# A change to a kernel

A Trainium2 kernel in raw Bass for eight cores. Each change is traced through the code before it is run; then its result is given, and at the end why.

## The inputs

From the reference program:

~~~python
D_MODEL = 2048
BATCH = 2
SEQ = 4096
DEPTH = 4
PLE_DIM = 256
ATTN_WIDTH = D_MODEL // 2
POOL_WIDTH = D_MODEL - ATTN_WIDTH
HEAD_DIM = 64
N_HEADS = ATTN_WIDTH // HEAD_DIM
N_KV_HEADS = max(1, N_HEADS // 8)
KV_GROUP = N_HEADS // N_KV_HEADS
WINDOW = 128
BLOCK = WINDOW
POOL_WINDOWS = (2, 4, 8, 16)
N_POOL_GROUPS = len(POOL_WINDOWS)
POOL_GROUP_DIM = POOL_WIDTH // N_POOL_GROUPS
REL_BUCKETS = 32
REL_MAX_DIST = 128
LN_EPS = 1e-5
DEEPNORM_ALPHA = (2.0 * DEPTH) ** 0.25
DEEPNORM_BETA = (8.0 * DEPTH) ** -0.25
Q_COLS = N_HEADS * HEAD_DIM
KV_COLS = N_KV_HEADS * HEAD_DIM
SPLIT_SIZES = (Q_COLS, KV_COLS, KV_COLS, ATTN_WIDTH, POOL_WIDTH, POOL_WIDTH)
SPLIT_POINTS = tuple(int(c) for c in np.cumsum(SPLIT_SIZES)[:-1])
IN_COLS = int(sum(SPLIT_SIZES))
def setup_inputs(seed: int = 0) -> dict:
    key = jax.random.key(seed)
    ks = jax.random.split(key, 14)
    f32 = jnp.float32
    x = jax.random.normal(ks[0], (BATCH, SEQ, D_MODEL), f32)
    p = jax.random.normal(ks[1], (DEPTH, BATCH, SEQ, PLE_DIM), f32)
    w_in = jax.random.normal(ks[2], (DEPTH, D_MODEL, IN_COLS), f32) * D_MODEL ** -0.5
    b_in = jax.random.normal(ks[3], (DEPTH, IN_COLS), f32) * 0.02
    w_out = jax.random.normal(ks[4], (DEPTH, D_MODEL, D_MODEL), f32) * (D_MODEL ** -0.5 * DEEPNORM_BETA)
    attn_sinks = jax.random.normal(ks[5], (DEPTH, N_HEADS), f32) * 0.5
    rel_bias = jax.random.normal(ks[6], (REL_BUCKETS, N_HEADS), f32) * 0.1
    w_pool = jax.random.normal(ks[7], (DEPTH, N_POOL_GROUPS, POOL_GROUP_DIM, POOL_GROUP_DIM), f32) * POOL_GROUP_DIM ** -0.5
    pool_scale = 1.0 + 0.1 * jax.random.normal(ks[8], (DEPTH, POOL_WIDTH), f32)
    w_ple = jax.random.normal(ks[9], (DEPTH, PLE_DIM, D_MODEL), f32) * PLE_DIM ** -0.5
    w_gate_ple = jax.random.normal(ks[10], (DEPTH, D_MODEL, D_MODEL), f32) * D_MODEL ** -0.5
    ln_gain = 1.0 + 0.02 * jax.random.normal(ks[11], (DEPTH, D_MODEL), f32)
    ln_bias = 0.02 * jax.random.normal(ks[12], (DEPTH, D_MODEL), f32)
    return {"x": x, "p": p, "w_in": w_in, "b_in": b_in, "w_out": w_out,
            "attn_sinks": attn_sinks, "rel_bias": rel_bias, "w_pool": w_pool,
            "pool_scale": pool_scale, "w_ple": w_ple, "w_gate_ple": w_gate_ple,
            "ln_gain": ln_gain, "ln_bias": ln_bias}
~~~

## The kernel

This version passes the check below. Parts that the changes do not touch are left out, as marked.

~~~python
import math
from contextlib import ExitStack
import numpy as np
import concourse.bass as bass
import concourse.mybir as mybir
from concourse.bass_utils import run_bass_kernel_spmd
F32 = mybir.dt.float32
BF16 = mybir.dt.bfloat16
U8 = mybir.dt.uint8
I32 = mybir.dt.int32
AF = mybir.ActivationFunctionType
ALU = mybir.AluOpType
AX = mybir.AxisListType
ESZ = {F32: 4, BF16: 2, U8: 1, I32: 4}
D = 2048
DC = 16
DEPTH = 4
B, S = 2, 4096
NCORES = 8
CHUNK = 1024
HALO = 512
T = CHUNK + HALO
NBLK = T // 128
KEEP = (NBLK - 1) * 128
ALPHA = (2.0 * DEPTH) ** 0.25
LN_EPS = 1e-5
SPLIT = 7
POOL_WINDOWS = (2, 4, 8, 16)
BIG = 1e30
NA = 34
CHUNK_AT = {"k": 0, "v": 1, "q": 2, "ga": 10, "u": 18, "gp": 26}
C_Q, C_K, C_GA, C_U, C_GP, C_PS, C_GAIN, C_BIAS, NCOL = 0, 8, 9, 17, 25, 33, 41, 57, 73
NSLOT = 5
ARENA_BYTES = 211456
class Arena:
    def __init__(self, tensor, size):
        self.t = tensor
        self.size = size
        self.top = 0
    def alloc(self, nbytes):
        off = (self.top + 31) // 32 * 32
        self.top = off + nbytes
        assert self.top <= self.size, ("SBUF arena overflow", self.top, self.size)
        return off
    def view(self, off, shape, dtype):
        n = int(np.prod(shape)) * ESZ[dtype]
        v = self.t[:, off:off + n].bitcast(dtype)
        if len(shape) == 1:
            return v
        names = "abcde"[:len(shape)]
        pat = "p (" + " ".join(names) + ") -> p " + " ".join(names)
        kw = {names[i]: shape[i] for i in range(len(shape) - 1)}
        return v.rearrange(pat, **kw)
    def new(self, shape, dtype):
        n = int(np.prod(shape)) * ESZ[dtype]
        off = self.alloc(n)
        return self.view(off, shape, dtype)
class Signal:
    def __init__(self, nc, stack, name, keys):
        self.sem = stack.enter_context(nc.semaphore(name))
        self.at = {k: i + 1 for i, k in enumerate(keys)}
        self.n = 0
    def __getitem__(self, key):
        return self.sem, self.at[key]
    def up(self, key):
        self.n += 1
        assert self.at[key] == self.n, key
        return self.sem, 1
class Landing:
    def __init__(self, nc, stack, name):
        self.sem = stack.enter_context(nc.semaphore(name))
        self.n = 0
    def up(self):
        self.n += 1
        return self.sem, 16
    def nth(self, n):
        return self.sem, 16 * n
ADD_AT = 3
NROOT = 15
class Slot:
    def __init__(self, kind, idx):
        self.kind, self.idx = kind, idx
        self.map = []
        self.square, self.add, self.part, self.root = [], [], [], []
        self.score, self.turn, self.value = [], [], []
class Pass:
    def __init__(self, l, half):
        self.l, self.half = l, half
        self.b0, self.b1 = (l + 1, SPLIT) if half == "A" else (SPLIT, NBLK)
        self.nb = self.b1 - self.b0
        self.cross = self.nb == 5 and l > 0
        self.ringed = not self.cross and self.nb > 4
        self.deep = 3 if self.cross else 2
        self.N = 128 * self.nb
        self.hal = 128 if half == "A" else 0
        self.wide = self.hal + self.N
        self.x0 = 128 * (self.b0 - 1)
        self.key0 = 0 if half == "A" else 1
        self.edge = 128 * (4 - self.b0) if half == "A" else None
        self.subs = [(j, i) for j in range(8) for i in range(self.nb)]
        seq = [("k", 0), ("v", 0), ("q", 0)]
        for j in range(4):
            a = "u" if j % 2 == 0 else "gp"
            ab = (j, j + 1) if j % 2 == 0 else (j - 1, j)
            seq += [(a, ab[0]), ("ga", j), ("g", 2 * j), (a, ab[1]), ("q", j + 1), ("g", 2 * j + 1)]
        seq += [("u", 4), ("ga", 4), ("g", 8), ("q", 5), ("u", 5), ("g", 9), ("ga", 5), ("gp", 4), ("q", 6), ("g", 10), ("gp", 5),
                ("ga", 6), ("g", 11), ("q", 7), ("u", 6), ("g", 12), ("ga", 7), ("u", 7), ("g", 13), ("gp", 6), ("g", 14),
                ("gp", 7), ("g", 15)]
        self.slots = [Slot(*k) for k in seq]
        last = len(seq) - 1
        at_slot = {(s.kind, s.idx): n for n, s in enumerate(self.slots)}
        for jb, with_chunk in enumerate([("ga", 1), ("q", 2), ("ga", 3), ("q", 4), ("q", 6), ("ga", 6)]):
            self.slots[at_slot[with_chunk]].map.append(jb)
        self.slots[-1].map = [6, 7]
        for d in range(16):
            self.slots[2 + d].square.append(d)
            self.slots[ADD_AT + d].add.append(d)
        for k in range(3):
            at = (19, 24, 30)[k]
            self.slots[at].part.append(k)
            for i in range(4):
                self.slots[at + i].root += [(k, 4 * i + m) for m in range(4) if 4 * i + m < NROOT]
        self.late = []
        at = 2
        for n, (j, i) in enumerate(self.subs):
            if self.nb > 5:
                at = n + 3 - (n > 10) - (n > 33)
            else:
                at = max(at + 1, at_slot["q", j] + 1, 3 + n * 42 // (len(self.subs) - 1))
            assert at > at_slot["q", j] and at + 3 > at_slot["ga", j]
            self.slots[at].score.append(n)
            self.slots[min(at + 2, last)].turn.append(n)
            to = at + (4 if self.cross else 3)
            (self.slots[to].value if to <= last else self.late).append(n)
def pool_steps(p):
    return [2 + 2 * (pg + 2) + (2 if p.half == "A" else 0) - (0 if p.half == "A" else 1) for pg in range(4)]
def splits(n):
    return [(a, min(a + 512, n)) for a in range(0, n, 512)]
def build_program(n_layers):
    L = n_layers
    assert L == DEPTH
    nc = bass.Bass("TRN2", target_bir_lowering=False)
    def dram(name, shape, kind="ExternalInput"):
        return nc.dram_tensor(name, list(shape), F32, kind=kind).ap()
    xT_d = dram("xT", [DC, 128, T])
    pT_d = dram("pT", [L, 128, 2, T])
    wA_d = dram("wA", [L, NA, 128, 2048])
    wP_d = dram("wP", [L, 4, 128, 512])
    wG_d = dram("wG", [L, DC, 128, 2048])
    wO_d = dram("wO", [L, DC, 128, 2048])
    wE_d = dram("wE", [L, DC, 128, 256])
    cols_d = dram("cols", [128, L * NCOL])
    sink_d = dram("sink", [128, L * 16])
    vbias_d = dram("vbias", [128, L * 128])
    bias_d = dram("bias", [128, 16 * 256])
    mask_d = dram("mask", [128, 256])
    flag_d = dram("flag", [128, 8])
    invc_d = dram("invc", [128, 64])
    ident_d = dram("ident", [128, 128])
    out_d = dram("outT", [DC, 128, CHUNK], kind="ExternalOutput")
    stack = ExitStack()
    arena_t = stack.enter_context(nc.sbuf_tensor("arena", [128, ARENA_BYTES], U8))
    psum_t = stack.enter_context(nc.psum_tensor("psum", [128, 8, 512], F32))
    A = Arena(arena_t, ARENA_BYTES)
    x_off = A.alloc(DC * KEEP * 4)
    X = A.view(x_off, [DC, KEEP], F32)
    rxh = A.alloc(24576)
    rab = A.alloc(24576)
    ET = A.new([16, 256], BF16)
    KT = A.new([2, 7 * 128], BF16)
    VT = A.new([7, 2, 128], BF16)
    WS = A.new([NSLOT, 2048], BF16)
    Q_off = A.alloc(2 * 1280)
    SC = A.new([2, 2, 257], F32)
    PR = A.new([2, 2, 256], BF16)
    PTT = A.new([2, 2, 256], BF16)
    gt_off = A.alloc(4 * 2560)
    u_off = A.alloc(2624)
    t_off = A.alloc(2 * 1344)
    pt_off = A.alloc(2560)
    WE = A.new([2, 256], BF16)
    WP = A.new([512], BF16)
    COLS = A.new([L, NCOL], F32)
    HALF = A.new([L, 24], F32)
    SINK = A.new([L, 8, 2], F32)
    VB = A.new([2, 128], F32)
    FLAG = A.new([8], F32)
    NEGF = A.new([1], F32)
    INVC = A.new([4, 16], F32)
    IDF = A.new([128], F32)
    IDENT = A.new([128], BF16)
    ONEF = A.new([128], F32)
    ONE = A.new([2], BF16)
    NEGM = A.new([2, 2], F32)
    SUM = A.new([2, 2], F32)
    REC = A.new([2, 2], F32)
    UC = A.new([8, 16], F32)
    ST = A.new([16], F32)
    VAR, TMP, RS, MR = (A.new([8], F32) for _ in range(4))
    def ring(s):
        return psum_t[:, 2 * s:2 * s + 2, :].rearrange("p a b -> p (a b)")
    score_bank = psum_t[:, 4, :]
    spare_banks = [psum_t[:, 5 - k:7 - k, :].rearrange("p a b -> p (a b)") for k in range(2)]
    turn_bank = psum_t[:, 6, 0:256].bitcast(BF16).rearrange("p (a b) -> p a b", a=2)
    stat_bank = psum_t[:, 6, :]
    sums_bank = psum_t[:, 5, :].rearrange("p (a b) -> p a b", a=2)
    value_bank = psum_t[:, 7, :]
    passes = [Pass(l, h) for l in range(L) for h in "AB"]
    first, final = passes[0], passes[-1]
    no = {p: i for i, p in enumerate(passes)}
    def prev(p):
        return passes[no[p] - 1] if no[p] else None
    def xh(p, dc, a, b):
        if p is first:
            return A.view(x_off, [DC, KEEP * 2], BF16)[:, dc, KEEP * 2 - p.wide + a:KEEP * 2 - p.wide + b]
        return A.view(rxh, [DC, p.wide], BF16)[:, dc, a:b]
    def ab(p, j):
        return A.view(rab, [DC, p.N], BF16)[:, j, :]
    def big_tile(p, k):
        if p is first:
            return A.view(gt_off + k * 3072 if k < 3 else rxh, [768], F32)
        return A.view(gt_off + k * 2560, [p.N], F32)
    def gate_a(p, j):
        return big_tile(p, j % 2)
    def th_tile(p):
        return big_tile(p, 2)
    def gate_p(p, jb):
        return big_tile(p, 3 if jb < 7 else 0)
    def q_tile(p, j):
        if p is first:
            return A.view(rxh + 3072 + (j % 2) * 1536, [768], BF16)
        return A.view(Q_off + (j % 2) * 1280, [p.N], BF16)
    def u_tile(p):
        return A.view(rxh + 6144 if p is first else u_off, [16 + p.N], F32)
    def t_tile(p, k):
        if p is first:
            return A.view(rxh + 9312 + k * 1600, [400], F32)
        return A.view(t_off + k * 1344, [336], F32)
    def p_tile(p):
        return A.view(rxh + 12544 if p is first else pt_off, [2, p.N], BF16)
    def y_tile(k, dch):
        return A.view(gt_off + k * 2560, [2, final.N], BF16)[:, dch % 2, :]
    def diag_tile(k):
        return A.view(gt_off + 5120 + k * 2560, [final.N], F32)
    def sums(q, k):
        if q is first:
            return A.view((rxh, rab)[k] + 20480, [6, 128], F32)
        if q is final:
            return A.view((gt_off + 5120, rab + 20480)[k], [q.nb, 128], F32)
        return X[:, 5 * k:5 * k + q.nb, 0:128]
    def squares(q, d):
        if q is first:
            return [(0, 4, A.view(rxh + 23552, [4, 128], BF16)), (4, 6, A.view(rab + 23552, [2, 128], BF16))]
        at = 128 * (d % 2)
        return [(0, q.nb, A.view(x_off, [DC, KEEP * 2], BF16)[:, 10:10 + q.nb, at:at + 128])]
    def root_tile(q, k, n):
        if q is first:
            return A.view((rxh, rab)[k] + 23552, [2, 128], F32)[:, 0:n, :]
        return X[:, 10 + 2 * k:10 + 2 * k + n, 0:128]
    def blocks(v):
        return v.rearrange("p (a b) -> p a b", b=128)
    def stat_parts(q):
        return [(a, min(a + 2, q.nb)) for a in range(0, q.nb, 2)]
    def diff_tile(p, j):
        return ab(p, 8 + (j + 2 if j < 6 else j))
    def edge_table(p):
        return A.view(rxh + 20480 if p is first else rab + 23552, [2, 256], BF16)
    def xrow(p, d):
        return X[:, d, p.x0:p.x0 + p.N]
    chunks, through = [], []
    for p in passes:
        for s in p.slots:
            chunks.append((p, s.kind, s.idx))
            through.append((p, s.kind, s.idx))
            if s.kind == "g" and p.ringed:
                through.append((p, "e", s.idx))
            through += [(p, "map", jb) for jb in s.map if jb == 6 or p.ringed and jb < 7]
        for d in range(DC):
            chunks.append((p, "o", d))
# ... lines 280 to 283 left out
    def bank(key):
        return ring(through_no[key] % 2) if key in through_no else spare_banks[1 if key[0].ringed else 0]
    def sig(name, keys):
        return Signal(nc, stack, name, list(keys))
# ... lines 288 to 293 left out
    sub_no = {k: i for i, k in enumerate(of_subs)}
    crossed = [(p, n) for p, n in of_subs if p.cross]
    straight = [(p, n) for p, n in of_subs if not p.cross]
    two_heads = [(p, n, hd) for p, n in of_subs for hd in range(2)]
    edges = [(p, n) for p, n in of_subs if p.half == "A" and p.b0 + p.subs[n][1] == 4]
    def normed_at(d):
        return [0, 1] if d == 0 else [d + 1] if d < DC - 1 else []
    def copied_at(q, d):
        if q is first and d in (13, 14):
            return [13, 14] if d == 14 else []
        return normed_at(d - 1) if d else []
    chunk_mm = sig("chunk_mm", chunks)
    ple_mm = sig("ple_mm", rows)
    map_mm = sig("map_mm", [(p, jb) for p in passes for jb in range(8)])
# ... lines 308 to 336 left out
    prob_out = sig("prob_out", two_heads)
# ... lines 338 to 356 left out
    NCONST = 6
    def last_sub(p):
        return p, len(p.subs) - 1
    def turned(key):
        if not key[0].cross:
            return turn_out[key]
        k = key[1] % 3
        return turn_in[k].nth(1 + [x for x in crossed if x[1] % 3 == k].index(key))
    def prob_tile(p, n):
        k = n % p.deep
        return PR[:, k] if k < 2 else A.view(rab + 21504, [2, 256], BF16)
    def turned_tile(p, n):
        k = n % p.deep
        return PTT[:, k] if k < 2 else A.view(rab + 20480, [2, 256], BF16)
    def values_through(p, n):
        if n >= p.deep:
            return value_mm[p, n - p.deep]
        return value_mm[last_sub(prev(p))] if prev(p) is not None else None
    def spare_users(p):
        order = []
        for s in p.slots:
            order += [("e", s.idx)] if s.kind == "g" and not p.ringed else []
            order += [("map", jb) for jb in s.map if jb == 7 or jb < 6 and not p.ringed]
            order += [("sum", k) for k in s.part if prev(p) is not None and k < len(stat_parts(prev(p)))]
        return order
    def sub_before(p, n, k=1):
        i = sub_no[p, n] - k
        return of_subs[i] if i >= 0 else None
    def pe_program(pe):
        def free_bank(key):
# ... lines 387 to 390 left out
            if kind == "k":
                pe.wait_ge(*k_out[p, 1])
            elif kind == "v":
                pe.wait_ge(*v_out[p])
            elif kind == "q":
                pe.wait_ge(*q_out[p, idx])
            elif kind == "u":
                pe.wait_ge(*u_out[p, idx])
            elif kind in ("ga", "gp"):
                pe.wait_ge(*gate_in[p, kind, idx])
            elif kind == "g":
                pe.wait_ge(*th_out[p, kind, idx])
            elif kind == "e":
                pe.wait_ge(*ple_sum[p, idx])
            elif kind == "map":
                pe.wait_ge(*b_out[p, idx])
            elif kind == "o":
                pe.wait_ge(*y_out[p, idx])
            else:
                pe.wait_ge(*spread_out[kind])
        def weights(key):
            n = chunk_no[key]
            pe.wait_ge(*w_in[n % NSLOT].nth(n // NSLOT + 1))
            return WS[:, n % NSLOT, :].rearrange("p (a b) -> p a b", a=DC)
        def wide_chunk(p, key, a, b):
            free_bank(key)
            W = weights(key)
            out = bank(key)
            if key[1] == "k" and no[p] >= 2:
                pe.wait_ge(*xh_out[p, DC - 1])
            for dc in range(DC):
                if key[1] == "k" and no[p] < 2 and dc % 2 == 0:
                    pe.wait_ge(*xh_in[p, dc // 2].nth(1))
                for c, d in splits(b - a):
                    mm = pe.matmul(out[:, c:d], lhsT=W[:, dc, :], rhs=xh(p, dc, a + c, a + d), start=(dc == 0), stop=(dc == DC - 1))
            mm.then_inc(*chunk_mm.up(key))
        def v_chunk(p):
            key = (p, "v", 0)
            free_bank(key)
            W = weights(key)
            out = bank(key)
            for i in range(p.wide // 128):
                for dc in range(DC):
                    mm = pe.matmul(out[:, i * 128:(i + 1) * 128], lhsT=xh(p, dc, i * 128, (i + 1) * 128), rhs=W[:, dc, :],
                                   start=(dc == 0), stop=(dc == DC - 1))
            mm.then_inc(*chunk_mm.up(key))
        def out_chunk(p, d):
            key = (p, "o", d)
            free_bank(key)
            W = weights(key)
            out = bank(key)
            order = [8, 9, 10, 11, 12, 13, 0, 1, 2, 3, 4, 5, 6, 14, 15, 7]
            for k, c in enumerate(order):
                if d == 0:
# ... lines 445 to 448 left out
                    if c == 0:
                        pe.wait_ge(*a_out[p, 7 * p.nb - 1])
                    if c == 7:
                        for n in p.late:
                            values(p, n)
                        pe.wait_ge(*a_out[last_sub(p)])
                for a, b in splits(p.N):
                    mm = pe.matmul(out[:, a:b], lhsT=W[:, c, :], rhs=ab(p, c)[:, a:b], start=(k == 0), stop=(k == DC - 1))
            mm.then_inc(*chunk_mm.up(key))
        def free_spare(p, user):
            users = spare_users(p)
            n = users.index(user)
            kind, k = users[n - 1]
            if n == 0:
                if no[p]:
                    pe.wait_ge(*b_out[prev(p), 7])
                    if not prev(p).cross:
                        pe.wait_ge(*turn_out[last_sub(prev(p))])
            elif kind == "e":
                pe.wait_ge(*ple_sum[p, k])
            elif kind == "map":
                pe.wait_ge(*b_out[p, k])
            else:
                pe.wait_ge(*root_step[prev(p), k, 1])
        def ple(p, d):
# ... lines 474 to 482 left out
            W = WE[:, n % 2, :].rearrange("p (a b) -> p a b", a=2)
# ... lines 484 to 487 left out
        def pool_map(p, jb):
            pg = jb // 2
            W = WP.rearrange("p (a b) -> p a b", a=2)
# ... lines 491 to 504 left out
        def scores(p, n):
# ... lines 506 to 511 left out
            if sub_before(p, n) is not None:
                pe.wait_ge(*score_in[sub_before(p, n) + (1,)])
            if n == 0 and no[p]:
                pe.wait_ge(*b_out[prev(p), 7])
            pe.matmul(score_bank, lhsT=q_tile(p, j)[:, i * 128:(i + 1) * 128], rhs=KT[:, :, i * 128:(i + 2) * 128], start=True,
                      stop=True).then_inc(*score_mm.up((p, n)))
        def turns(p, n):
            P = prob_tile(p, n)
            pe.wait_ge(*prob_out[p, n, 1])
            if n:
                pe.wait_ge(*turn_out[p, n - 1])
            elif prev(p) is not None:
                pe.wait_ge(*b_out[prev(p), 7])
            for hd in range(2):
                for kc in range(2):
                    cols = slice(kc * 128, (kc + 1) * 128)
                    mm = pe.transpose(out=turn_bank[:, hd, cols], in_=P[:, hd, cols], identity=IDENT)
            mm.then_inc(*turn_mm.up((p, n)))
        def values(p, n):
            j, i = p.subs[n]
            PT = turned_tile(p, n)
# ... lines 533 to 539 left out
            for kc in range(2):
                for hd in range(2):
                    mm = pe.matmul(value_bank[:, 0:128], lhsT=VT[:, i + kc, hd, :], rhs=PT[:, hd, kc * 128:(kc + 1) * 128],
                                   start=(kc == 0 and hd == 0), stop=(kc == 1 and hd == 1))
            mm.then_inc(*value_mm.up((p, n)))
        def stats(d):
            pe.wait_ge(*y_sq[d])
            if d == 0:
                pe.wait_ge(*b_out[final, 7])
            for k in range(2):
                for i in range(final.nb):
                    mm = pe.matmul(stat_bank[:, k * final.nb + i:k * final.nb + i + 1], lhsT=y_tile(k, d)[:, i * 128:(i + 1) * 128],
                                   rhs=ONE[:, 0:1], start=(d == 0 and k == 0 and i == 0), stop=(d == DC - 1), skip_group_check=True)
            mm.then_inc(*stat_mm.up(d))
        def spread(k):
            key = (final, ("r", "mr")[k], 0)
            free_bank(key)
            pe.wait_ge(*stat_step[14 + k])
            for a, b in splits(final.N):
                mm = pe.matmul(bank(key)[:, a:b], lhsT=ONEF, rhs=diag_tile(k)[:, a:b], start=True, stop=True)
            mm.then_inc(*spread_mm.up(key[1]))
        def sum_up(q, k):
            a, b = stat_parts(q)[k]
            if k == 0:
                pe.wait_ge(*row_sum[q, DC - 1, 1])
            free_spare(passes[no[q] + 1], ("sum", k))
            for i in range(2):
                mm = pe.matmul(sums_bank[:, i, 0:128 * (b - a)], lhsT=ONEF, rhs=sums(q, i)[:, a:b, :], start=True, stop=True)
            mm.then_inc(*sums_mm.up((q, k)))
        pe.wait_ge(*init["ident"])
        for p in passes:
            q = prev(p)
            for s in p.slots:
                if s.kind == "v":
                    v_chunk(p)
                elif s.kind == "k":
                    wide_chunk(p, (p, "k", 0), 0, p.wide)
                elif s.kind == "u":
                    wide_chunk(p, (p, "u", s.idx), max(p.hal - 16, 0), p.wide)
                else:
# ... lines 580 to 582 left out
                if s.kind == "g":
                    ple(p, s.idx)
                if not p.cross:
                    for n in s.turn:
                        turns(p, n)
# ... lines 588 to 591 left out
                for k in s.part:
                    if q is not None and k < len(stat_parts(q)):
                        sum_up(q, k)
            for d in range(DC):
                out_chunk(p, d)
                if p is final and d:
                    stats(d - 1)
        stats(DC - 1)
        spread(0)
        spread(1)
    def act_program(act):
        def col(p, k):
            return COLS[:, p.l, k:k + 1]
        def gate(p, kind, idx):
            key = (p, kind, idx)
            n = th_no[key]
            tile = gate_a(p, idx) if kind == "ga" else gate_p(p, idx)
            act.wait_ge(*chunk_mm[key])
            if kind == "ga" and idx > 1:
                act.wait_ge(*a_out[p, (idx - 1) * p.nb - 1])
            if kind == "gp" and 0 < idx < 7:
                act.wait_ge(*b_out[p, idx - 1])
            if kind == "gp" and idx == 7:
                act.wait_ge(*a_out[p, 7 * p.nb - 1])
            act.activation(out=tile, in_=bank(key)[:, 0:p.N], func=AF.Identity,
                           bias=col(p, (C_GA if kind == "ga" else C_GP) + idx)).then_inc(*gate_in.up(key))
# ... lines 618 to 621 left out
        def tanh(p, d):
            key = (p, "g", d)
            act.wait_ge(*chunk_mm[key])
            act.wait_ge(*th_done[th_users[th_no[key] - 1]])
            act.activation(out=th_tile(p), in_=bank(key)[:, 0:p.N], func=AF.Tanh, scale=0.5).then_inc(*th_out.up(key))
        def spread(k):
            name = ("r", "mr")[k]
            act.wait_ge(*spread_mm[name])
            act.activation(out=sums(final, 1 - k), in_=blocks(bank((final, name, 0))[:, 0:final.N]), func=AF.Copy).then_inc(*spread_out.up(name))
        def square(q, d):
            bufs = 1 if q is first else 2
            act.wait_ge(*y_out[q, d])
            if d >= bufs:
                act.wait_ge(*row_sum[q, d - bufs, 1])
            for a, b, place in squares(q, d):
                done = act.activation(out=place, in_=blocks(xrow(q, d))[:, a:b, :], func=AF.Square)
            done.then_inc(*row_sq.up((q, d)))
        def ln_final(q, d):
            act.wait_ge(*ln_sub[q, d])
            act.activation(out=xrow(q, d), in_=xrow(q, d), func=AF.Identity, bias=col(q, C_BIAS + d),
                           scale=col(q, C_GAIN + d)).then_inc(*ln_out.up((q, d)))
        act.wait_ge(*const_in.nth(NCONST))
        act.wait_ge(*init["half2"])
        for p in passes:
            q = prev(p)
            for s in p.slots:
                key = (p, s.kind, s.idx)
                if s.kind == "k":
                    act.wait_ge(*chunk_mm[key])
                    if p.half == "B":
                        act.wait_ge(*carry[q, "k"])
                    elif q is not None:
                        act.wait_ge(*score_mm[last_sub(q)])
                    elif no[p] == 0:
                        act.wait_ge(*init["zero"])
                    for hd in range(2):
                        half = slice(64 * hd, 64 * hd + 64)
                        act.activation(out=KT[half, hd, p.key0 * 128:p.key0 * 128 + p.wide], in_=bank(key)[half, 0:p.wide], func=AF.Identity,
                                       bias=COLS[half, p.l, C_K:C_K + 1]).then_inc(*k_out.up((p, hd)))
                elif s.kind == "q":
                    act.wait_ge(*chunk_mm[key])
                    if s.idx > 1:
                        act.wait_ge(*score_mm[p, (s.idx - 1) * p.nb - 1])
                    act.activation(out=q_tile(p, s.idx), in_=bank(key)[:, 0:p.N], func=AF.Identity,
                                   bias=col(p, C_Q + s.idx)).then_inc(*q_out.up((p, s.idx)))
                elif s.kind == "u":
                    act.wait_ge(*chunk_mm[key])
                    if s.idx:
                        act.wait_ge(*pool_step[p, s.idx - 1, pool_steps(p)[(s.idx - 1) // 2] - 1])
                    h = 0 if p.half == "A" else 16
                    act.activation(out=u_tile(p)[:, h:], in_=bank(key)[:, 0:16 - h + p.N], func=AF.Identity,
                                   bias=col(p, C_U + s.idx)).then_inc(*u_out.up((p, s.idx)))
                elif s.kind == "g":
                    tanh(p, s.idx)
                elif s.kind in ("ga", "gp"):
                    gate(p, s.kind, s.idx)
                for n in s.turn if not p.cross else []:
                    act.wait_ge(*turn_mm[p, n])
                    if values_through(p, n) is not None:
# ... lines 681 to 705 left out
    def dve_program(dve):
        def gate(p, kind, idx):
            key = (p, kind, idx)
            tile = gate_a(p, idx) if kind == "ga" else gate_p(p, idx)
            dve.wait_ge(*th_out[key])
            dve.scalar_tensor_tensor(out=tile, in0=th_tile(p), scalar=1.0, in1=tile, op0=ALU.add, op1=ALU.mult).then_inc(*th_done.up(key))
        def residual(p, d):
# ... lines 713 to 715 left out
            dve.scalar_tensor_tensor(out=th, in0=th, scalar=1.0, in1=bank((p, "e", d))[:, 0:p.N], op0=ALU.add,
                                     op1=ALU.mult).then_inc(*ple_sum.up((p, d)))
            if no[p] < 2 and d % 4 == 0:
                dve.wait_ge(*x_in[p, d // 4].nth(1))
            if no[p] >= 2:
# ... lines 721 to 724 left out
        def pool_mix(p, jb):
            key = (p, "map", jb)
            dve.wait_ge(*th_done[p, "gp", jb])
            dve.wait_ge(*map_mm[p, max(jb, 7) if jb >= 6 else jb])
            dve.scalar_tensor_tensor(out=ab(p, 8 + jb), in0=bank(key)[:, 0:p.N], scalar=HALF[:, p.l, 16 + jb:17 + jb],
                                     in1=gate_p(p, jb), op0=ALU.mult, op1=ALU.mult).then_inc(*b_out.up((p, jb)))
        def pooling(p, j, h):
# ... lines 732 to 735 left out
            H = p.N // 2
            def up():
                pooled.append(len(pooled))
                return pool_step.up((p, j, pooled[-1]))
            def done():
                return pool_step[p, j, pooled[-1]]
# ... lines 742 to 760 left out
            dve.scalar_tensor_tensor(out=out[:, h * H:(h + 1) * H], in0=src[:, 0:H], scalar=1.0 / w, in1=u[:, base:base + H],
                                     op0=ALU.mult, op1=ALU.subtract).then_inc(*up())
            if p.half == "A" and 0 <= p.edge - h * H < H:
                c = p.edge - h * H
                fix = t_tile(p, (pg + 1) % 2)[:, 0:16]
# ... lines 766 to 789 left out
        def score_norm(p, n):
            k = sub_no[p, n] % 2
            dve.wait_ge(*prob_exp[p, n, 1])
            dve.reciprocal(out=REC[:, k, :], in_=SUM[:, k, :]).then_inc(*prob_rec.up((p, n)))
            dve.wait_ge(*prob_rec[p, n])
            if n >= p.deep:
                dve.wait_ge(*(turned((p, n - p.deep)) if p.cross else turn_mm[p, n - p.deep]))
            elif prev(p) is not None:
                dve.wait_ge(*value_mm[last_sub(prev(p))])
            for hd in range(2):
                dve.tensor_scalar(out=prob_tile(p, n)[:, hd, :], in0=SC[:, k, hd, 0:256], scalar1=REC[:, k, hd:hd + 1], scalar2=None,
                                  op0=ALU.mult).then_inc(*prob_out.up((p, n, hd)))
        def attended(p, n):
            j, i = p.subs[n]
            cols = slice(i * 128, (i + 1) * 128)
            dve.wait_ge(*value_mm[p, n])
            dve.wait_ge(*th_done[p, "ga", j])
            dve.scalar_tensor_tensor(out=ab(p, j)[:, cols], in0=value_bank[:, 0:128], scalar=0.5, in1=gate_a(p, j)[:, cols],
                                     op0=ALU.mult, op1=ALU.mult).then_inc(*a_out.up((p, n)))
        def statistics():
            nb = final.nb
            def up(k):
                return stat_step.up(k)
            def need(k):
                dve.wait_ge(*stat_step[k])
            mean, var, r, tmp, mr = ST[:, 0:nb], VAR[:, 0:nb], RS[:, 0:nb], TMP[:, 0:nb], MR[:, 0:nb]
            dve.wait_ge(*stat_mm[DC - 1])
            dve.tensor_scalar(out=ST[:, 0:2 * nb], in0=stat_bank[:, 0:2 * nb], scalar1=1.0 / D, scalar2=None, op0=ALU.mult).then_inc(*up(0))
            need(0)
            dve.tensor_tensor(out=tmp, in0=mean, in1=mean, op=ALU.mult).then_inc(*up(1))
            need(1)
            dve.scalar_tensor_tensor(out=var, in0=ST[:, nb:2 * nb], scalar=4.0 * LN_EPS, in1=tmp, op0=ALU.add, op1=ALU.subtract).then_inc(*up(2))
            need(2)
            dve.tensor_scalar(out=r.bitcast(I32), in0=var.bitcast(I32), scalar1=-0.5, scalar2=float(0x5f3759df), op0=ALU.mult,
# ... lines 824 to 833 left out
        def diagonals():
            nb = final.nb
            dve.wait_ge(*stat_step[13])
            for k, v in enumerate((RS[:, 0:nb], MR[:, 0:nb])):
                dve.tensor_tensor(out=blocks(diag_tile(k)), in0=IDF.unsqueeze(1).broadcast_to([128, nb, 128]),
                                  in1=v.unsqueeze(2).broadcast_to([128, nb, 128]), op=ALU.mult).then_inc(*stat_step.up(14 + k))
        def root(q, k, i):
            a, b = stat_parts(q)[k]
# ... lines 842 to 847 left out
            else:
                dve.wait_ge(*root_step[q, k, i - 1])
                if i == 1:
                    done = dve.tensor_scalar(out=var, in0=two, scalar1=1.0 / D, scalar2=4.0 * LN_EPS, op0=ALU.mult, op1=ALU.add)
                elif i == 2:
                    done = dve.tensor_tensor(out=tmp, in0=mean, in1=mean, op=ALU.mult)
                elif i == 3:
                    done = dve.tensor_tensor(out=var, in0=var, in1=tmp, op=ALU.subtract)
                elif i == 4:
                    done = dve.tensor_scalar(out=r.bitcast(I32), in0=var.bitcast(I32), scalar1=-0.5, scalar2=float(0x5f3759df), op0=ALU.mult,
                                             op1=ALU.add)
                elif i == 14:
                    done = dve.tensor_tensor(out=mean, in0=mean, in1=var, op=ALU.mult)
                elif i % 3 == 2:
                    done = dve.tensor_tensor(out=tmp, in0=r, in1=r, op=ALU.mult)
                elif i % 3 == 0:
                    done = dve.scalar_tensor_tensor(out=tmp, in0=tmp, scalar=-0.5, in1=var, op0=ALU.mult, op1=ALU.mult)
                else:
# ... lines 866 to 882 left out
        def normalise(q, ds):
            k = len(stat_parts(q)) - 1
            for d in ds:
                dve.wait_ge(*(spread_out["r"] if q is final else root_step[q, k, 13]))
                dve.tensor_tensor(out=blocks(xrow(q, d)), in0=blocks(xrow(q, d)), in1=sums(q, 1)[:, 0:q.nb, :],
                                  op=ALU.mult).then_inc(*ln_mul.up((q, d)))
            for d in ds:
                dve.wait_ge(*(spread_out["mr"] if q is final else root_step[q, k, 14]))
                dve.wait_ge(*ln_mul[q, d])
                dve.tensor_tensor(out=blocks(xrow(q, d)), in0=blocks(xrow(q, d)), in1=sums(q, 0)[:, 0:q.nb, :],
                                  op=ALU.subtract).then_inc(*ln_sub.up((q, d)))
        dve.memset(ONE, 1.0).then_inc(*init.up("one"))
# ... lines 895 to 906 left out
        for p in passes:
            q = prev(p)
            scored, half_done = [], None
            for s in p.slots:
# ... lines 911 to 915 left out
                if s.kind == "v":
                    dve.wait_ge(*chunk_mm[p, "v", 0])
                    if q is not None:
                        dve.wait_ge(*value_mm[last_sub(q)])
                    nv = p.wide // 128
                    if p.l >= 2 and p.half == "A":
                        dve.wait_ge(*vb_in[p.l].nth(1))
                    halves = VT.rearrange("p n a (b c) -> p n (a b) c", b=2)[:, p.key0:p.key0 + nv, 0:4:3, :]
                    dve.tensor_tensor(out=halves, in0=bank((p, "v", 0))[:, 0:p.wide].rearrange("p (n a c) -> p n a c", n=nv, a=2),
                                      in1=VB[:, p.l % 2, :].rearrange("p (a c) -> p a c", a=2).unsqueeze(1).broadcast_to([128, nv, 2, 64]),
                                      op=ALU.add).then_inc(*v_out.up(p))
                elif s.kind == "ga":
                    gate(p, "ga", s.idx)
                elif s.kind == "gp":
                    gate(p, "gp", s.idx)
                elif s.kind == "g":
                    residual(p, s.idx)
                if p is first and s.kind == "q" and s.idx == 0:
                    dve.wait_ge(*table_in.nth(2))
                    dve.scalar_tensor_tensor(out=ET, in0=ET, scalar=8.0, in1=PR[:, 0, 0, :].unsqueeze(1).broadcast_to([128, 16, 256]), op0=ALU.mult,
# ... lines 936 to 956 left out
            if p.half == "A":
                dve.wait_ge(*score_mm[last_sub(p)])
                dve.tensor_copy(out=KT[:, :, 0:128], in_=KT[:, :, p.N:p.N + 128]).then_inc(*carry.up((p, "k")))
                dve.wait_ge(*value_mm[last_sub(p)])
                dve.tensor_copy(out=VT[:, 0, :, :], in_=VT[:, p.nb, :, :]).then_inc(*carry.up((p, "v")))
            nx = passes[no[p] + 1] if 1 <= no[p] < len(passes) - 1 else None
            def next_copy(k):
                a = nx.x0 - nx.hal
                dve.wait_ge(*ln_out[q, k])
                if q is first and k >= 13:
                    dve.wait_ge(*ln_sub[q, DC - 1])
                dve.tensor_copy(out=xh(nx, k, 0, nx.wide), in_=X[:, k, a:a + nx.wide]).then_inc(*xh_out.up((nx, k)))
            for d in range(DC):
                if q is not None:
                    normalise(q, normed_at(d))
                if nx is not None:
                    for k in copied_at(q, d):
                        next_copy(k)
                dve.wait_ge(*chunk_mm[p, "o", d])
                dve.wait_ge(*th_done[p, "g", DC - 1])
                dve.scalar_tensor_tensor(out=xrow(p, d), in0=bank((p, "o", d))[:, 0:p.N], scalar=2.0, in1=xrow(p, d), op0=ALU.mult,
                                         op1=ALU.add).then_inc(*y_out.up((p, d)))
        statistics()
        diagonals()
        for d in range(0, DC, 2):
            normalise(final, [d, d + 1])
    def pool_program(pool):
        def load(key):
            p, kind, idx = key
            n = chunk_no[key]
            if n >= NSLOT:
                pool.wait_ge(*chunk_mm[chunks[n - NSLOT]])
            src = wG_d[p.l, idx] if kind == "g" else wO_d[p.l, idx] if kind == "o" else wA_d[p.l, CHUNK_AT[kind] + idx]
            pool.dma_start(out=WS[:, n % NSLOT, :], in_=src).then_inc(*w_in[n % NSLOT].up())
        def x_copy(p, k):
            for_two = xT_d[2 * k:2 * k + 2, :, (p.b0 * 128 - p.hal):p.b1 * 128].rearrange("a p t -> p a t")
            if p is first:
                dst = A.view(x_off, [DC, KEEP * 2], BF16)[:, 2 * k:2 * k + 2, KEEP * 2 - p.wide:]
            else:
                dst = A.view(rxh, [DC, p.wide], BF16)[:, 2 * k:2 * k + 2, :]
            pool.dma_start(out=dst, in_=for_two).then_inc(*xh_in[p, k].up())
        for p in passes:
            for s in p.slots:
                key = (p, s.kind, s.idx)
                if s.kind == "g":
                    if s.idx == 0:
                        if p is not first:
                            pool.wait_ge(*ple_mm[prev(p), DC - 1])
                        pool.dma_start(out=p_tile(p), in_=pT_d[p.l][:, :, p.b0 * 128:p.b1 * 128]).then_inc(*pt_in.up())
                    n = DC * no[p] + s.idx
                    if n >= 2:
                        pool.wait_ge(*ple_mm[rows[n - 2]])
                    pool.dma_start(out=WE[:, n % 2, :], in_=wE_d[p.l, s.idx]).then_inc(*we_in[n % 2].up())
                if s.kind == "gp" and s.idx % 2 == 1:
                    n = 4 * no[p] + s.idx // 2
                    if n:
                        pool.wait_ge(*map_mm[passes[(n - 1) // 4], 2 * ((n - 1) % 4) + 1])
                    pool.dma_start(out=WP, in_=wP_d[p.l, s.idx // 2]).then_inc(*wp_in.up())
                load(key)
                if p is first and s.kind == "k":
                    for k in range(8):
                        x_copy(p, k)
                if p is first and s.kind == "u" and s.idx == 0:
                    pool.dma_start(out=ET.rearrange("p a b -> p (a b)"), in_=bias_d).then_inc(*table_in.up())
                    pool.dma_start(out=PR[:, 0, 0, :], in_=mask_d).then_inc(*table_in.up())
            for d in range(DC):
                load((p, "o", d))
                if p is first and d == 4:
                    pool.wait_ge(*ple_mm[p, DC - 1])
                    pool.wait_ge(*b_out[p, 7])
                    pool.wait_ge(*score_mm[last_sub(p)])
                if p is first and 4 <= d < 12:
                    x_copy(passes[1], d - 4)
    def sp_program(sp):
        for dst, src in ((COLS.rearrange("p a b -> p (a b)"), cols_d), (SINK.rearrange("p a b c -> p (a b c)"), sink_d),
                         (VB.rearrange("p a b -> p (a b)"), vbias_d[:, 0:256]), (FLAG, flag_d),
                         (INVC.rearrange("p a b -> p (a b)"), invc_d), (IDF, ident_d)):
            sp.dma_start(out=dst, in_=src).then_inc(*const_in.up())
        for p in passes[:2]:
            for k in range(4):
                if k:
                    sp.wait_ge(*chunk_mm[p, "g", 4 * k - 4])
                elif p is first:
                    sp.wait_ge(*chunk_mm[p, "k", 0])
                else:
                    sp.wait_ge(*chunk_mm[first, "g", DC - 1])
                sp.dma_start(out=X[:, 4 * k:4 * k + 4, p.x0:p.x0 + p.N],
                             in_=xT_d[4 * k:4 * k + 4, :, p.b0 * 128:p.b1 * 128].rearrange("a p t -> p a t")).then_inc(*x_in[p, k].up())
        def turn(p, n):
            sp.wait_ge(*prob_out[p, n, 1])
            if values_through(p, n) is not None:
                sp.wait_ge(*values_through(p, n))
            sp.dma_start_transpose(out=turned_tile(p, n).rearrange("p a (b c) -> p (a b) c", b=2),
                                   in_=prob_tile(p, n).rearrange("p a b -> p (a b)")).then_inc(*turn_in[n % 3].up())
        for p in passes:
            if no[p] in (1, 3):
                l = (no[p] + 3) // 2
                sp.wait_ge(*v_out[p])
                sp.dma_start(out=VB[:, l % 2, :], in_=vbias_d[:, l * 128:(l + 1) * 128]).then_inc(*vb_in[l].up())
            if p.cross:
                for n in range(len(p.subs)):
                    turn(p, n)
        for p in passes[-2:]:
            for d in range(DC):
                sp.wait_ge(*ln_out[p, d])
                sp.dma_start(out=out_d[d][:, p.b0 * 128 - HALO:p.b1 * 128 - HALO], in_=xrow(p, d)).then_inc(*out_done.up())
        sp.wait_ge(*out_done.nth(2 * DC))
    block = stack.enter_context(nc.Block())
    block.tensor(pe_program)
    block.scalar(act_program)
    block.vector(dve_program)
    block.gpsimd(pool_program)
    block.sync(sp_program)
    stack.close()
    mybir.codegen_inst_isa_subclasses(nc)
    return nc
def _t5_bucket(dist):
    max_exact = 16
    d = np.maximum(dist, 0)
    d_f = np.maximum(d, 1).astype(np.float64)
    large = max_exact + (np.log(d_f / max_exact) / math.log(128 / max_exact) * (32 - max_exact)).astype(np.int64)
    large = np.minimum(large, 31)
    return np.where(d < max_exact, d, large)
def _const_tables():
    q = np.arange(128)[:, None]
    k = np.arange(256)[None, :]
    dist = q + 128 - k
    mask = np.where((dist >= 0) & (dist < 128), 0.0, -BIG).astype(np.float32)
    bucket = _t5_bucket(np.clip(dist, 0, 255))
    t = np.arange(16)
    std = np.zeros((4, 16), np.float32)
    head = np.zeros((4, 16), np.float32)
    for pg, w in enumerate(POOL_WINDOWS):
        std[pg] = 1.0 / w
        head[pg] = 1.0 / np.minimum(t + 1, w)
    return bucket, mask, std, head
def _pair_cols(j):
    return np.concatenate([64 * j + np.arange(64), 512 + 64 * j + np.arange(64)])
def _layer_weights(inp, l):
    w_in = np.asarray(inp["w_in"][l], np.float32)
    b_in = np.asarray(inp["b_in"][l], np.float32)
    def chunk(cols):
        w = w_in[:, cols]
        return w.reshape(DC, 128, 128).transpose(1, 0, 2).reshape(128, 2048)
    where = {"k": [1024 + np.arange(128)], "v": [1152 + np.arange(128)],
             "q": [_pair_cols(j) for j in range(8)], "ga": [1280 + _pair_cols(j) for j in range(8)],
             "u": [2304 + 128 * j + np.arange(128) for j in range(8)],
             "gp": [3328 + 128 * j + np.arange(128) for j in range(8)]}
    wA = np.empty((NA, 128, 2048), np.float32)
    cols = np.empty((128, NCOL), np.float32)
    for kind, lists in where.items():
        for j, c in enumerate(lists):
            wA[CHUNK_AT[kind] + j] = chunk(c)
    for j in range(8):
        cols[:, C_Q + j] = b_in[where["q"][j]]
        cols[:, C_GA + j] = b_in[where["ga"][j]]
        cols[:, C_U + j] = b_in[where["u"][j]]
        cols[:, C_GP + j] = b_in[where["gp"][j]]
        cols[:, C_PS + j] = np.asarray(inp["pool_scale"][l], np.float32)[128 * j:128 * j + 128]
    cols[:, C_K] = b_in[where["k"][0]]
    for d in range(DC):
# ... lines 1118 to 1121 left out
    def ochunks(w, kc):
        r = w.reshape(kc, 128, DC, 128).transpose(2, 1, 0, 3)
        return np.ascontiguousarray(r).reshape(DC, 128, kc * 128)
# ... lines 1125 to 1131 left out
_PROG_CACHE = {}
def _get_prog(n_layers):
    if n_layers not in _PROG_CACHE:
        _PROG_CACHE[n_layers] = build_program(n_layers)
    return _PROG_CACHE[n_layers]
def _run_layers(x_full, inp, layers):
# ... lines 1138 to 1150 left out
    sink = np.tile(np.concatenate([w[6] for w in lw])[None], (128, 1)).astype(np.float32)
    vbias = np.tile(np.concatenate([w[7] for w in lw])[None], (128, 1)).astype(np.float32)
    p_all = np.asarray(inp["p"], np.float32)
    in_maps = []
    for c in range(NCORES):
# ... lines 1156 to 1165 left out
        pT = np.ascontiguousarray(ps.transpose(0, 2, 1)).reshape(nl, 2, 128, T).transpose(0, 2, 1, 3)
        first = ch == 0
        in_maps.append({
            "xT": xT, "pT": np.ascontiguousarray(pT),
            "wA": wA, "wP": wP, "wG": wG, "wO": wO, "wE": wE,
            "cols": cols, "sink": sink, "vbias": vbias, "bias": bias, "mask": mask,
            "flag": np.full((128, 8), 0.0 if first else 1.0, np.float32),
            "invc": np.tile((inv_head if first else inv_std).reshape(1, 64), (128, 1)).astype(np.float32),
            "ident": np.eye(128, dtype=np.float32),
# ... lines 1175 to 1182 left out
def kernel(**inputs):
    x = np.asarray(inputs["x"], np.float32)
    return _run_layers(x, inputs, list(range(DEPTH)))
~~~

## The check

Each version is built for the chip and then run in the instruction-level simulator with its race detector on. The run must end, and the outputs must be finite and agree with the reference within bounds. A version can fail by a data race, a semaphore race, a deadlock, NaN or inf, wrong values, a read of memory that it has not written, or a refusal by the build. The simulator fills memory that was never written with NaN and refuses most reads of bytes that still belong to an earlier tile. The race detector takes semaphore waits and drains, with what follows from them, as order. Queue order serves between TensorE's matmuls and transposes, except in the row-tile case below; on another engine it does not order a compute instruction's write after an earlier compute instruction's read, whatever the distance. It also counts as data races, when nothing orders them, two engines on one PSUM bank and 32-partition quadrant, reads included; two matmuls from different row tiles of one tiling mode into one bank and quadrant; and two Pool instructions in which different Q7 cores both read or both write the same 16 partitions, the cores being counted from each operand's start partition. A wait on an engine's compute instruction covers its earlier compute instructions. Most reads of SBUF or PSUM bytes last written under another tensor's name are refused, padding included.

## Change 1, to the kernel above

~~~diff
--- before.py
+++ after.py
@@ -88,9 +88,9 @@
         self.l, self.half = l, half
         self.b0, self.b1 = (l + 1, SPLIT) if half == "A" else (SPLIT, NBLK)
         self.nb = self.b1 - self.b0
-        self.cross = self.nb == 5 and l > 0
+        self.cross = self.nb == 5
         self.ringed = not self.cross and self.nb > 4
-        self.deep = 3 if self.cross else 2
+        self.deep = 3 if self.cross and l > 0 else 2
         self.N = 128 * self.nb
         self.hal = 128 if half == "A" else 0
         self.wide = self.hal + self.N
@@ -130,7 +130,7 @@
             assert at > at_slot["q", j] and at + 3 > at_slot["ga", j]
             self.slots[at].score.append(n)
             self.slots[min(at + 2, last)].turn.append(n)
-            to = at + (4 if self.cross else 3)
+            to = at + self.deep + 1
             (self.slots[to].value if to <= last else self.late).append(n)
 def pool_steps(p):
     return [2 + 2 * (pg + 2) + (2 if p.half == "A" else 0) - (0 if p.half == "A" else 1) for pg in range(4)]
@@ -1034,12 +1034,12 @@
             sp.dma_start(out=dst, in_=src).then_inc(*const_in.up())
         for p in passes[:2]:
             for k in range(4):
-                if k:
+                if p is not first:
+                    sp.wait_ge(*chunk_mm[first, "o", 4 * k])
+                elif k:
                     sp.wait_ge(*chunk_mm[p, "g", 4 * k - 4])
-                elif p is first:
+                else:
                     sp.wait_ge(*chunk_mm[p, "k", 0])
-                else:
-                    sp.wait_ge(*chunk_mm[first, "g", DC - 1])
                 sp.dma_start(out=X[:, 4 * k:4 * k + 4, p.x0:p.x0 + p.N],
                              in_=xT_d[4 * k:4 * k + 4, :, p.b0 * 128:p.b1 * 128].rearrange("a p t -> p a t")).then_inc(*x_in[p, k].up())
         def turn(p, n):
~~~

### Trace

1. The diff, in order.
 - `self.cross` loses `and l > 0`, so `ringed`, the PSUM bank choice and the transpose route may move.
 - `self.deep` gains `and l > 0`; it picks the PR/PTT slots.
 - `to = at + self.deep + 1` sets the slot where `values` runs.
 - The SP loads of X for the second pass now wait on `chunk_mm[first, "o", 4 * k]`, for `x_in[p, k]`.

2. Which passes move? The nb values are 0A 6, 0B 5, 1A 5, 1B 5, 2A 4, 2B 5, 3A 3, 3B 5. Only 0B (passes[1]) changes: cross, not ringed, deep 2. For the others `to` is at+4 when deep is 3 and at+3 otherwise, as before.

3. Schedule of 0B: its nb>5 branch was never taken, so `at` is unchanged and both asserts still hold. There are 50 slots, last=49. n=0 has at=3 and values at 6; n=20 has at=3+840//39=24 and values at 27; n=39 has at=45 and values at 48. `late` is empty, so `a_out[p, 7*nb-1]`, awaited at c==0, has its `values` issued earlier.

4. X loads. Pass 0B owns X[:, :, 768:1408]. The first pass keeps its bf16 copy at columns 2816-896=1920 to 2815, that is float columns 960 to 1407. Could a load overwrite it during a read? Every projection precedes the "o" chunks on PE, whose matmuls complete in order, and `chunk_mm[first, "o", 0]` follows "g" 15. The first pass's residual rows are columns 0 to 767, disjoint. Loads wait on o 0, 4, 8 and 12; `residual` of 0B reads after `x_in[p, d // 4]`.

5. Does SP jam? The loads stand ahead of all turns. The old waits on 0B's own "g" chunks would have held turn 0 behind chunk "g" 8; the new ones need only first-pass output chunks. After them come `v_out[p]`, the VB load into slot 0, and the turns. Nothing in the first pass waits on an SP item behind those loads.

6. Slots at depth 2. `prob_tile` and `turned_tile` use k=0,1 only, so rab+20480 and rab+21504, where `sums(first, 1)` lives (20480 to 23551), stay untouched. PR: `score_norm` n=0,1 waits `value_mm[last_sub(first)]`, which follows the first pass's transposes; n=2 waits `turned((p, 0))`, so the DMA has read PR[0]. PTT: `turn` n=0,1 waits that same value matmul; n=2 waits `value_mm[p, 0]`. Pass 1A then restarts on `value_mm[last_sub(prev)]`.

7. Counts. `turn_in[n % 3]` is matched by `key[1] % 3` and the index in `crossed`, now 40 entries longer at the front. n=0 is nth 1, n=3 nth 2, n=39 nth 14; 1A's n=0 is nth 15. Are two DMAs ever open on one semaphore? Turn n+3 waits `value_mm[p, n+1]`, which comes after turn n landed, given that `values` waits on its turned tile; that wait lies in omitted lines.

8. Cycle at depth 2? `score_norm(n)` needs turn n-2, which needs `value_mm[n-4]`, on PE at slot a(n-4)+3, at most a(n)-1. For n=20 that is values(16), at=3+17=20, slot 23, while scores(20) is at 24. PE is thus never asked to pass the slot of the norm. The placement of `score_norm` within DVE slots is omitted; the printed dependencies show no loop.

9. PSUM. 0B's "e" and maps 0 to 5 and 7 move to banks 5 and 6 (N=640 takes 128 columns of bank 6). The first pass's turn bank is 6 and its map 7 used 4 and 5. `free_spare` at n==0 waits `b_out[prev(p), 7]` and, because first is not cross, `turn_out[last_sub(prev(p))]`. 0B runs no PE transposes and ACT skips them, so bank 6 has no second user there.

10. Sums of the first pass: three parts of 256 columns in bank 5, at slots 19, 24, 30. `spare_users` lists them among the "e" and map users, and the next user waits `root_step[prev(p), k, 1]`, the last printed step to read `two`. Scores in bank 4 wait `b_out[prev(p), 7]`. At 1A the previous pass is cross, so only `b_out` is needed.

11. Operands: `dma_start_transpose` moves 2-byte SBUF tiles of the existing shapes, from SP alone, so the Trainium skill's hazard of two transposing streams does not arise. PR and PTT are written before use.

12. Omitted parts of `values`, `pool_map`, `free_bank` and `scores` cannot be checked. The riskiest new access is 0B's "e" matmul into bank 6 after the first pass's transposes, closed by the `turn_out` wait in `free_spare`. No fault was found; the forecast is a pass.

Verdict before the run: it passes the check (chance of passing: 86 in 100).

### Result

The version passed the check.

## Why change 1 passed

A near version failed with a data race:

~~~text
RaceCondition: Single-core race (core 0)
READ(arena) without proper synchronization with prior op WRITE(arena) which is DVE instruction #663, but this READ is only synchronized with DVE instructions through #662.
Prior Instruction I-25845 : DVE TensorScalarPtr out=[dt.bfloat16@arena_set+68096:[[105728, 128], [1, 256]]] in=[dt.float32@arena_set+44416:[[52864, 128], [1, 256]], dt.float32@arena_set+52648:[[52864, 128], [1, 1]]] op0=AluOpType.mult reverse0=False op1=AluOpType.bypass reverse1=False apply_transpose=False is_tensor_scalar_addr=False is_scalar_tensor_tensor=False is_tensor_tensor_scan=False negate_second_output=False  update:S[prob_out]++1
[cut]
~~~

From that version to this one:

~~~diff
--- before.py
+++ after.py
@@ -91,5 +91,5 @@
         self.cross = self.nb == 5
         self.ringed = not self.cross and self.nb > 4
-        self.deep = 3 if self.cross else 2
+        self.deep = 3 if self.cross and l > 0 else 2
         self.N = 128 * self.nb
         self.hal = 128 if half == "A" else 0
@@ -131,5 +131,5 @@
             self.slots[at].score.append(n)
             self.slots[min(at + 2, last)].turn.append(n)
-            to = at + (4 if self.cross else 3)
+            to = at + self.deep + 1
             (self.slots[to].value if to <= last else self.late).append(n)
 def pool_steps(p):
~~~

The place most likely to break is where pass 0B, now `cross`, would at depth 3 keep its third probability and turned tiles. Those sit at `rab + 21504` and `rab + 20480`, 1,024 bytes each. During 0B, `sums(first, 1)` occupies `rab + 20480` for 3,072 bytes, so both tiles would fall inside it. `self.deep = 3 if self.cross and l > 0 else 2` keeps 0B on the two slots of PR and PTT.

The near version's run shows what that line prevents. The message's output is bf16 element 68096, byte 136192. With `rab` at 114688, that is `rab + 21504`, head 0 of the third probability tile. Its input, float element 44416 (byte 177664), is SC slot 0.

The message does not print the reader. Apart from the tile's own transpose, which waits on `prob_out[p, n, 1]`, the printed views put only `sums(first, 1)` on those bytes during 0B. The reader is likely a DVE add into those sums, whose body is left out: the adds stand at slots `ADD_AT + d`, 3 to 18, and sub-block 2 (2 % 3 = 2, even) is scored at slot 5. `sum_up(first, 1)`, with blocks 2 to 3, reads exactly `rab + 21504` to `rab + 22527` later, at slot 24. The rule, from the message and check, is that a read must be ordered after the last write. Ordering that read alone would not help: probabilities would still overwrite live sums. That overwriting on a chip is not run.

The trace in hindsight. Step 3 is false on sub-block 20: it left out the term `at_slot["q", j] + 1`. Chunk `("q", 4)` is at slot 25, so sub-block 20 is scored at 26 and its values run at 29. Step 8's example has the same error: values(16) is at slot 24 and scores(20) at 26. Its general bound still holds, because `at` grows by at least one per sub-block. Step 6 decided it: depth 2 leaves `prob_tile` and `turned_tile` on k = 0 and 1, so the sums at `rab + 20480` to 23551 stay whole. The closing step instead named the bank 6 matmul as the riskiest access; that too is closed by the printed `turn_out` wait in `free_spare`. Step 7 leaned on the left-out `values` for the wait on the turned tile. Step 8 left the DVE position of `score_norm` open, and step 10 rested partly on the left-out body of `root`. The pass settles those three doubts for the simulator only; the chip is not run.

To carry over. When a pass is switched to a deeper buffering scheme, compute the byte range of each extra slot and check what else lives there during that pass, including data the previous pass leaves to be reduced.
